# Rework of stage buffer pools, issue priorities and hand-over timing between the mixer and FFN stages of a two-layer fp32-split trunk kernel

A Trainium2 kernel in Tile, reviewed for correctness before it was run.

## The reference

~~~python
import jax, jax.numpy as jnp
from jax import lax
import numpy as np
D_MODEL = 1024
BATCH = 1
SEQ = 1024
DEPTH = 2
CHUNK = 64
POOL_WINDOWS = (2, 4, 8, 16)
POOL_GROUPS = len(POOL_WINDOWS)
D_POOL = D_MODEL // 2
POOL_GW = D_POOL // POOL_GROUPS
D_CONV = D_MODEL // 2
CONV_WIDTH = 31
D_IN_EVEN = D_POOL + 2 * D_CONV
D_MIX_EVEN = D_POOL + D_CONV
SGU_LEN = 2 * CHUNK
SGU_HEADS = 4
D_SGU = D_MODEL
SGU_HD = D_SGU // SGU_HEADS
D_FF = 2816
FFN_CONV_WIDTH = 3
N_EVEN = (DEPTH + 1) // 2
N_ODD = DEPTH // 2
EPS = 1e-6
kernel_name = "pool_conformer_sgu_convffn_hybrid"
def rms_norm(x, g):
    xf = x.astype(jnp.float32)
    y = xf * lax.rsqrt(jnp.mean(xf * xf, axis=-1, keepdims=True) + EPS)
    return (y * g.astype(jnp.float32)).astype(x.dtype)
def layer_norm(x, g, b):
    xf = x.astype(jnp.float32)
    mu = jnp.mean(xf, axis=-1, keepdims=True)
    xc = xf - mu
    var = jnp.mean(xc * xc, axis=-1, keepdims=True)
    y = xc * lax.rsqrt(var + EPS) * g.astype(jnp.float32) + b.astype(jnp.float32)
    return y.astype(x.dtype)
def causal_dwconv(x, w, b):
    k, c = w.shape
    y = lax.conv_general_dilated(
        x, w.astype(x.dtype)[:, None, :], window_strides=(1,), padding=[(k - 1, 0)],
        dimension_numbers=("NWC", "WIO", "NWC"), feature_group_count=c)
    return y + b.astype(x.dtype)
def multiscale_pool_residual(u):
    s = u.shape[1]
    uf = u.astype(jnp.float32)
    cs = jnp.pad(jnp.cumsum(uf, axis=1), ((0, 0), (1, 0), (0, 0), (0, 0)))
    pos = jnp.arange(s)
    outs = []
    for g, w in enumerate(POOL_WINDOWS):
        c = cs[:, :, g]
        lower = jnp.pad(c, ((0, 0), (w - 1, 0), (0, 0)))[:, :s]
        cnt = jnp.minimum(pos + 1, w).astype(jnp.float32)[None, :, None]
        outs.append((c[:, 1:] - lower) / cnt)
    pooled = jnp.stack(outs, axis=2)
    return (pooled - uf).astype(u.dtype)
def pool_conv_mixer(h, w_in, pool_w, pool_scale, conv_w, conv_b, cn_g, cn_b, w_out):
    bsz, s, _ = h.shape
    z = h @ w_in
    za = z[..., :D_POOL]
    zb_val = z[..., D_POOL:D_POOL + D_CONV]
    zb_gate = z[..., D_POOL + D_CONV:]
    pa = multiscale_pool_residual(za.reshape(bsz, s, POOL_GROUPS, POOL_GW))
    ya = jnp.einsum("bsgc,gcd->bsgd", pa, pool_w).reshape(bsz, s, D_POOL) * pool_scale
    gl = zb_val * jax.nn.sigmoid(zb_gate)
    yb = jax.nn.silu(layer_norm(causal_dwconv(gl, conv_w, conv_b), cn_g, cn_b))
    return jnp.concatenate([ya, yb], axis=-1) @ w_out
def sgu_mixer(h, w_in, vn_g, vn_b, w_s, b_s, w_out):
    bsz, s, _ = h.shape
    z = jax.nn.gelu(h @ w_in, approximate=False)
    u, v = jnp.split(z, 2, axis=-1)
    v = layer_norm(v, vn_g, vn_b)
    n = s // SGU_LEN
    v = v.reshape(bsz, n, SGU_LEN, SGU_HEADS, SGU_HD)
    mask = jnp.tril(jnp.ones((SGU_LEN, SGU_LEN), dtype=bool))
    ws = jnp.where(mask[None], w_s, jnp.zeros_like(w_s)).astype(v.dtype)
    sv = jnp.einsum("hqp,bnphd->bnqhd", ws, v) + b_s.T.astype(v.dtype)[None, None, :, :, None]
    return (u * sv.reshape(bsz, s, D_SGU)) @ w_out
def conv_ffn(h, w_up, conv_w, conv_b, w_down):
    z = causal_dwconv(h @ w_up, conv_w, conv_b)
    a, g = jnp.split(z, 2, axis=-1)
    return (jax.nn.silu(g) * a) @ w_down
def setup_inputs(seed: int = 0) -> dict:
    key = jax.random.key(seed)
    ks = iter(jax.random.split(key, 32))
    def nrm(shape, scale):
        return jax.random.normal(next(ks), shape, jnp.float32) * scale
    def gain(shape):
        return 1.0 + nrm(shape, 0.02)
    return {
        "x": nrm((BATCH, SEQ, D_MODEL), 1.0),
        "ev_w_in": nrm((N_EVEN, D_MODEL, D_IN_EVEN), D_MODEL ** -0.5),
        "ev_pool_w": nrm((N_EVEN, POOL_GROUPS, POOL_GW, POOL_GW), POOL_GW ** -0.5),
        "ev_pool_scale": gain((N_EVEN, D_POOL)),
        "ev_conv_w": nrm((N_EVEN, CONV_WIDTH, D_CONV), CONV_WIDTH ** -0.5),
        "ev_conv_b": nrm((N_EVEN, D_CONV), 0.02),
        "ev_cn_g": gain((N_EVEN, D_CONV)),
        "ev_cn_b": nrm((N_EVEN, D_CONV), 0.02),
        "ev_w_out": nrm((N_EVEN, D_MIX_EVEN, D_MODEL), D_MIX_EVEN ** -0.5),
        "od_w_in": nrm((N_ODD, D_MODEL, 2 * D_SGU), D_MODEL ** -0.5),
        "od_vn_g": gain((N_ODD, D_SGU)),
        "od_vn_b": nrm((N_ODD, D_SGU), 0.02),
        "od_w_s": nrm((N_ODD, SGU_HEADS, SGU_LEN, SGU_LEN), SGU_LEN ** -0.5),
        "od_b_s": nrm((N_ODD, SGU_HEADS, SGU_LEN), 0.02),
        "od_w_out": nrm((N_ODD, D_SGU, D_MODEL), D_SGU ** -0.5),
        "ffn_w_up": nrm((DEPTH, D_MODEL, 2 * D_FF), D_MODEL ** -0.5),
        "ffn_conv_w": nrm((DEPTH, FFN_CONV_WIDTH, 2 * D_FF), FFN_CONV_WIDTH ** -0.5),
        "ffn_conv_b": nrm((DEPTH, 2 * D_FF), 0.02),
        "ffn_w_down": nrm((DEPTH, D_FF, D_MODEL), D_FF ** -0.5),
        "mix_norm_g": gain((DEPTH, D_MODEL)),
        "ffn_norm_g": gain((DEPTH, D_MODEL)),
        "final_norm_g": gain((D_MODEL,)),
    }
def reference(x, ev_w_in, ev_pool_w, ev_pool_scale, ev_conv_w, ev_conv_b, ev_cn_g, ev_cn_b,
              ev_w_out, od_w_in, od_vn_g, od_vn_b, od_w_s, od_b_s, od_w_out,
              ffn_w_up, ffn_conv_w, ffn_conv_b, ffn_w_down,
              mix_norm_g, ffn_norm_g, final_norm_g):
    for l in range(DEPTH):
        h = rms_norm(x, mix_norm_g[l])
        i = l // 2
        if l % 2 == 0:
            x = x + pool_conv_mixer(h, ev_w_in[i], ev_pool_w[i], ev_pool_scale[i],
                                    ev_conv_w[i], ev_conv_b[i], ev_cn_g[i], ev_cn_b[i],
                                    ev_w_out[i])
        else:
            x = x + sgu_mixer(h, od_w_in[i], od_vn_g[i], od_vn_b[i], od_w_s[i], od_b_s[i],
                              od_w_out[i])
        x = x + conv_ffn(rms_norm(x, ffn_norm_g[l]), ffn_w_up[l], ffn_conv_w[l],
                         ffn_conv_b[l], ffn_w_down[l])
    return rms_norm(x, final_norm_g)
_first_inputs = setup_inputs
def setup_inputs(seed=0):
    import zlib
    import numpy as np
    out = dict(_first_inputs(seed))
    spreads = {}
    factors = {'ev_pool_scale': 4.755,
     'ev_conv_b': 3.378,
     'ev_cn_g': 5.334,
     'ev_cn_b': 6.501,
     'od_vn_g': 8.0,
     'od_vn_b': 8.0,
     'od_b_s': 5.919,
     'ffn_conv_b': 3.22,
     'mix_norm_g': 3.075,
     'ffn_norm_g': 3.156,
     'final_norm_g': 2.753}
    for name, (base, spread) in spreads.items():
        noise = np.random.default_rng([zlib.crc32(name.encode()), seed]).standard_normal(out[name].shape)
        drawn = base * np.exp(spread * noise) if base else spread * noise
        out[name] = __import__('jax').numpy.asarray(drawn.astype(out[name].dtype))
    for name, factor in factors.items():
        out[name] = (out[name] * factor).astype(out[name].dtype)
    return out
_drawn_inputs = setup_inputs
def setup_inputs(seed=0):
    import zlib
    import numpy as np
    out = dict(_drawn_inputs(seed))
    spreads = {}
    factors = {'ev_cn_g': 16.396,
     'ev_cn_b': 14.254,
     'od_vn_g': 42.027,
     'od_vn_b': 41.798,
     'od_b_s': 31.504,
     'final_norm_g': 20.642,
     'ev_pool_scale': 3.537,
     'ffn_conv_b': 3.458,
     'ffn_norm_g': 3.464}
    for name, (base, spread) in spreads.items():
        noise = np.random.default_rng([zlib.crc32(name.encode()), seed]).standard_normal(out[name].shape)
        drawn = base * np.exp(spread * noise) if base else spread * noise
        out[name] = __import__('jax').numpy.asarray(drawn.astype(out[name].dtype))
    for name, factor in factors.items():
        out[name] = (out[name] * factor).astype(out[name].dtype)
    return out
~~~

## The kernel before

This version passed the check below.

Parts that the change does not touch are left out, as marked.

~~~python
from contextlib import ExitStack, contextmanager, nullcontext
import numpy as np
import concourse.bass as bass
import concourse.tile as tile
from concourse import mybir
from concourse._compat import with_exitstack
from concourse.masks import make_identity
F32 = mybir.dt.float32
F32R = mybir.dt.float32r
BF16 = mybir.dt.bfloat16
AF = mybir.ActivationFunctionType
ALU = mybir.AluOpType
PSUM = bass.MemoryType.PSUM
P = 128
D = 1024
S = 1024
HS = S // 2
KT = D // P
DP = 512
WINDOWS = (2, 4, 8, 16)
CW = 31
DFF = 2816
NF = DFF // P
NB = 2
PAD = 32
NSIDE = (9, 6, 8, 12)
LEAD = 6
LN0 = (36, 10, 4)
LN1 = (8, 10, 5)
WARM = 9
N0LAG = (20, 33)
NORM_LAG = ((8, 10), (6, 5))
EPS = 1e-6
COLS = {}
_n = 0
for _name, _w in (
# ... lines 37 to 45 left out
    ("vn_b", KT),
    ("fconv_w", 2 * 3 * 2 * NF),
    ("fconv_b", 2 * 2 * NF),
):
    COLS[_name] = _n
    _n += _w
NCOLS = _n
@with_exitstack
def trunk_kernel(ctx: ExitStack, tc: tile.TileContext, a: dict, out: bass.AP):
    nc = tc.nc
    xT, cols_d = a["xT"], a["cols"]
    const = ctx.enter_context(tc.tile_pool(name="const", bufs=1))
    xpool = ctx.enter_context(tc.tile_pool(name="xpool", bufs=1))
    actp = ctx.enter_context(tc.tile_pool(name="actp", bufs=28))
    npool = ctx.enter_context(tc.tile_pool(name="npool", bufs=2))
    tiny = ctx.enter_context(tc.tile_pool(name="tiny", bufs=2))
    now = {}
    @contextmanager
    def stage(name, psum):
        with (
            tc.tile_pool(name=name, bufs=1, reuse_waits="tile") as mp,
            tc.tile_pool(name=f"ps_{name}", bufs=psum, space=PSUM, reuse_waits="tile") as pp,
        ):
            now.update(mp=mp, pp=pp)
            yield mp
    def ps(name):
        return now["pp"].tile([P, HS], F32, tag="pp", name=name)
    def ps2(name):
        return [ps(f"{name}_{h}") for h in range(2)]
    def width(h):
        return HS if h < 2 else HS // 2
    def half(h):
        lo = h * HS if h < 2 else HS + (h - 2) * HS // 2
        return slice(lo, lo + width(h))
    pend = []
    def later(n, fn):
        pend.append([n, fn])
    def tick(n=1):
        for p in pend:
            p[0] -= n
        while True:
            due = [p for p in pend if p[0] <= 0]
            if not due:
# ... lines 89 to 91 left out
    zero = const.tile([P, HS], BF16, name="zero")
    nc.vector.memset(zero, 0.0)
    ident = const.tile([P, P], F32, name="ident")
    make_identity(nc, ident)
    ones = const.tile([P, 1], F32, name="ones")
    nc.vector.memset(ones, 1.0)
    mean_c = const.tile([P, 1], F32, name="mean_c")
    nc.vector.memset(mean_c, 1.0 / DP)
    mhalf = const.tile([P, 4], F32, name="mhalf")
    nc.vector.memset(mhalf, -0.5)
    inv_cnt = const.tile([P, 16], F32, name="inv_cnt")
    for t in range(16):
        nc.gpsimd.memset(inv_cnt[:, t : t + 1], 1.0 / (t + 1))
    table = const.tile([P, 1], F32, name="table")
    nc.scalar.activation(table, ones, AF.Sigmoid)
    g0 = const.tile([P, KT], F32, name="g0")
    nc.scalar.dma_start(g0, cols_d[:, COLS["mix_g"] : COLS["mix_g"] + KT])
    cols = const.tile([P, NCOLS], F32, name="cols")
    def col(name, i):
        c = COLS[name] + i
        return cols[:, c : c + 1]
    def split(src, H, L, leng=None):
        made = nc.scalar.copy(H, src)
        (leng or nc.gpsimd).tensor_tensor(L, src, H.bitcast(F32), op=ALU.subtract)
        return made
    def load_split(src_ap, shape, name, leng=None):
        mp = now["mp"]
        raw = mp.tile(shape, F32, tag="wr", name=f"r_{name}", bufs=2)
        nc.sync.dma_start(raw, src_ap)
        H = mp.tile(shape, F32R, tag="wh", name=f"H_{name}", bufs=4)
        L = mp.tile(shape, F32R, tag="wh", name=f"L_{name}", bufs=4)
        split(raw, H, L, leng)
        return H, L
    def wtile(w_d, name, leng=None):
        return load_split(w_d, [P, KT, P], name, leng=leng)
    def mm3(outs, wH, wL, xs, first, last):
        for o, (xH, xL) in zip(outs, xs):
            nc.tensor.matmul(o, wH, xH, start=first, stop=False)
            nc.tensor.matmul(o, wH, xL, start=False, stop=False)
        for o, (xH, xL) in zip(outs, xs):
            nc.tensor.matmul(o, wL, xH, start=False, stop=last)
        tick(sum(o.shape[-1] for o in outs) / HS)
    def gemm_half(o, W, act, h, ks=range(KT)):
        for k in ks:
            mm3([o], W[0][:, k], W[1][:, k], [act[k][h]], k == 0, k == KT - 1)
    def gemm(W, act, name):
        pt = ps2(f"p_{name}")
        for k in range(KT):
            mm3(pt, W[0][:, k], W[1][:, k], act[k], k == 0, k == KT - 1)
        return pt
    def gemm_pair(Ws, act, name):
        pts = [[None, None] for _ in range(2)]
        for h in range(2):
            for i in range(2):
                pts[i][h] = ps(f"p_{name}{i}_{h}")
                gemm_half(pts[i][h], Ws[i], act, h)
        return pts
    def token_sums(st, srcs):
        for tb in range(srcs[0].shape[-1] // P):
            for i, s in enumerate(srcs):
                nc.tensor.matmul(
                    st[:, tb : tb + 1],
                    s[:, tb * P : (tb + 1) * P],
                    ones,
# ... lines 156 to 158 left out
    def rstd(st, n, scale, name):
        v = tiny.tile([P, n], F32, tag="v", name=f"v_{name}")
        nc.vector.tensor_scalar(v, st[:, :n], scale, EPS, op0=ALU.mult, op1=ALU.add)
        r = tiny.tile([P, n], F32, tag="r", name=f"r_{name}")
        nc.gpsimd.tensor_tensor(r, v, mhalf[:, :n], op=ALU.pow)
        return r
    def bcast(r, name):
        st = ps(f"bc_{name}")
        n = r.shape[-1]
        for tb in range(n):
            nc.tensor.matmul(
                st[:, tb * P : (tb + 1) * P],
                r[:, tb : tb + 1].broadcast_to([P, P]),
                ident,
                start=True,
                stop=True,
            )
        return st[:, : n * P]
    x = [xpool.tile([P, S], F32, name=f"x{k}") for k in range(KT)]
    class Norm:
# ... lines 179 to 181 left out
        def feed(self, k, h, eng=nc.vector):
            n = f"{self.name}{k}{h}"
            acc = self.acc[h]
            sq = self.pool.tile([P, width(h)], F32, tag=self.tags[eng in acc], name=f"sq_{n}", bufs=2)
            nc.scalar.activation(sq, x[k][:, half(h)], AF.Square)
            if eng in acc:
                eng.tensor_tensor(acc[eng], acc[eng], sq, op=ALU.add)
            else:
                acc[eng] = sq
        def apply(self, h, fn, d0, d1):
            n = f"{self.name}{h}"
            def stats():
                st = ps(f"st_{n}")
                token_sums(st, list(self.acc[h].values()))
                r = rstd(st, width(h) // P, 1.0 / D, n)
                later(d1, lambda: fn(h, bcast(r, n)))
            later(d0, stats)
        def to(self, act):
            def fn(h, rb):
                for k in range(KT):
                    hf = npool.tile([P, HS], F32, tag="hf", name=f"hf_{self.name}{k}{h}", bufs=3)
                    nc.vector.scalar_tensor_tensor(
                        hf, x[k][:, half(h)], col(self.g, self.off + k), rb, op0=ALU.mult, op1=ALU.mult
                    )
                    H, L = act_half(act, k, h)
                    split(hf, H, L, nc.vector if k % 2 == 0 else nc.gpsimd)
            return fn
    def new_act(n):
        return [[None, None] for _ in range(n)]
    def act_half(act, k, h):
        t = actp.tile([P, 2, HS], F32R, tag="act", name=f"act{k}{h}")
        act[k][h] = [t[:, i] for i in range(2)]
        return act[k][h]
    def out_proj(w_d, act, nxt, fin, name, order=range(KT)):
        for h in range(2):
            for m in range(KT):
                W = wtile(w_d[m], f"{name}{m}_{h}")
                o = ps(f"po_{name}{h}{m}")
                for i, k in enumerate(order):
                    mm3([o], W[0][:, k], W[1][:, k], [act[k][h]], i == 0, i == KT - 1)
                nc.vector.tensor_tensor(x[m][:, half(h)], o, x[m][:, half(h)], op=ALU.add)
                nxt.feed(m, h)
            nxt.apply(h, fin, *NORM_LAG[h])
    def put_set(sets, p, src, leng):
        t = actp.tile([P, 2, HS], F32R, tag="act", name="set")
        nc.scalar.copy(t[:, 0], src)
        leng.tensor_tensor(t[:, 1], src, t[:, 0].bitcast(F32), op=ALU.subtract)
        sets[p].append((t[:, 0], t[:, 1]))
    def new_sets():
        return {p: [] for p in range(1, 8)}
    UP_BUFS = {"raw": 4, "hl": 8, "z": 3}
    DOWN_BUFS = {"raw": 10, "S": 4, "hl": 7}
    def buf(tag, shape, dtype, name):
        return now["mp"].tile(shape, dtype, tag=tag, name=name, bufs=now["bufs"][tag])
    def hf_tile(name):
        return npool.tile([P, HS], F32, tag="hf", name=name, bufs=3)
    def matmul3(o, H, L, xH, xL, first, last):
        nc.tensor.matmul(o, H, xH, start=first, stop=False, skip_group_check=True)
        nc.tensor.matmul(o, H, xL, start=False, stop=False, skip_group_check=True)
        nc.tensor.matmul(o, L, xH, start=False, stop=last, skip_group_check=True)
    class Quad:
        def __init__(self, name, load, sets, evict):
            self.name, self.sets, self.evict = name, sets, evict
            self.load, self.a, self.sums = load, None, None
        def blocks(self):
            if self.a is None:
                self.a = self.load()
            return self.a
        def parts(self, src, name):
            t = buf("hl", [P, 2, 4 * P], F32R, f"w{name}_{self.name}")
            H, L = [t[:, i].rearrange("p (k c) -> p k c", c=P) for i in range(2)]
            nc.scalar.copy(H, src)
            nc.gpsimd.tensor_tensor(L, src, H.bitcast(F32), op=ALU.subtract)
            return H, L
        def operand(self, p):
            a11, a12, a21, a22 = self.blocks()
            if p == 5:
                s = buf("hl", [P, 2, 4 * P], F32, f"S_{self.name}")
                self.sums = [s[:, i].rearrange("p (k c) -> p k c", c=P) for i in range(2)]
                s1, s2 = self.sums
                nc.gpsimd.tensor_tensor(s1, a21, a22, op=ALU.add)
                nc.gpsimd.tensor_tensor(s2, s1, a11, op=ALU.subtract)
            if p == 7:
                s3, s4 = self.sums
                nc.gpsimd.tensor_tensor(s3, a11, a21, op=ALU.subtract)
                nc.gpsimd.tensor_tensor(s4, a12, s4, op=ALU.subtract)
            src = {1: a11, 2: a12, 4: a22}[p] if p in (1, 2, 4) else self.sums[{5: 0, 6: 1, 7: 0, 3: 1}[p]]
            return self.parts(src, p)
        def product(self, W, B, o, start):
            for k in range(4):
                matmul3(o, W[0][:, k], W[1][:, k], *B[k], start and k == 0, k == 3)
                tick()
        def bank(self, tag):
            return now["pq"].tile([P, HS], F32, tag=tag, name=f"{tag}_{self.name}")
        def copy_on(self, tag, src):
            o = self.bank(tag)
            if (tag, now["primed"].get(tag, 0)) in (("qb", 0), ("qb", 1), ("qe", 0), ("qe", 1)):
                now["primed"][tag] = now["primed"].get(tag, 0) + 1
                nc.tensor.matmul(o, zero[:, :P], zero, start=True, stop=True)
            nc.scalar.copy(o, src)
            return o
        def step(self, p):
            W, B = self.operand(p), self.sets[p]
            if p == 1:
                self.qa = self.bank("qa")
                self.product(W, B, self.qa, True)
                self.qb = self.copy_on("qb", self.qa)
            elif p == 5:
                self.qe = self.bank("qe")
                self.product(W, B, self.qe, True)
                self.s5 = hf_tile(f"s5_{self.name}")
                nc.scalar.copy(self.s5, self.qe)
            elif p == 6:
                self.product(W, B, self.qb, False)
                nc.vector.tensor_tensor(self.qe, self.qb, self.s5, op=ALU.add)
            elif p == 2:
                self.product(W, B, self.qa, False)
                self.evict(0, 0, self.qa)
            elif p == 7:
                self.product(W, B, self.qb, False)
                c22 = ps(f"c22_{self.name}")
                nc.vector.tensor_tensor(c22, self.qb, self.s5, op=ALU.add)
                self.evict(1, 1, c22)
            elif p == 3:
                self.product(W, B, self.qe, False)
                self.evict(0, 1, self.qe)
            else:
                self.product(W, B, self.qb, False)
                self.evict(1, 0, self.qb)
        def early(self):
            W = self.W = [None, None, None, None]
            a = self.blocks()
            o = [None, None]
            self.on = [None, None]
            for part in range(2):
                W[2 * part] = self.parts(a[2 * part], f"e{2 * part}")
                o[part] = self.bank("qa")
                self.product(W[2 * part], self.sets[1], o[part], True)
                self.on[part] = self.copy_on(("qb", "qe")[part], o[part])
            for part in range(2):
                W[2 * part + 1] = self.parts(a[2 * part + 1], f"e{2 * part + 1}")
                self.product(W[2 * part + 1], self.sets[2], o[part], False)
                self.evict(part, 0, o[part])
        def late(self):
            for part in range(2):
                for i, p in enumerate((5, 3)):
                    self.product(self.W[2 * part + i], self.sets[p], self.on[part], False)
                self.evict(part, 1, self.on[part])
    def run_quads(quads, n_early):
        for q in quads[:n_early]:
            q.early()
        for q in quads[:n_early]:
            q.late()
        n = len(quads)
        order = [(n_early, 1), (n_early, 5)]
        for i in range(n_early, n):
            order += [(i, 6), (i, 2), (i + 1, 1), (i, 7), (i, 3), (i + 1, 5), (i, 4)]
        for i, p in order:
            if i < n:
                quads[i].step(p)
    def first_sets(nxt, sets):
        b0, b1 = [], []
        n = nxt.name
        def minus(eng, o, one, two):
            eng.tensor_tensor(o, one, two, op=ALU.subtract)
        def others(k):
            last = k == 3
            b12, b22 = b1[k][:, 0], b1[k][:, 1]
            t1, b21 = b0[k][:, 0], b0[k][:, 1]
            minus(nc.vector, t1, b22, t1)
            put_set(sets, 6, t1, nc.vector)
            t4 = hf_tile(f"t4_{n}") if last else b21
            minus(nc.gpsimd, t4, b21, t1)
            put_set(sets, 4, t4, nc.gpsimd)
            t3 = hf_tile(f"t3_{n}") if last else b12
            minus(nc.gpsimd, t3, b22, b12)
            put_set(sets, 7, t3, nc.vector)
        def fn(h, rb):
            def norm(k, o):
                nc.vector.scalar_tensor_tensor(
                    o, x[k][:, half(h)], col(nxt.g, nxt.off + k), rb, op0=ALU.mult, op1=ALU.mult
                )
            for k in range(4):
                b = actp.tile([P, 2, HS], F32, tag="act", name=f"b{h}_{n}{k}")
                (b1 if h else b0).append(b)
                for i in range(2):
                    norm(k + 4 * i, b[:, i])
                if h == 0:
                    for i in range(2):
                        put_set(sets, 1 + i, b[:, i], (nc.vector, nc.gpsimd)[i])
                else:
                    put_set(sets, 3, b[:, 1], nc.gpsimd)
                    t1 = b0[k][:, 0]
                    minus(nc.vector, t1, b[:, 0], t1)
                    put_set(sets, 5, t1, nc.vector)
                    later(14 + 6 * k, lambda k=k: others(k))
        return fn
    NP = NF // 2
    EARLY = 2
    def up(layer, sets, hid_d):
        def load(j):
            def fn():
                raws = []
                for part in range(2):
                    r = buf("raw", [P, KT, P], F32, f"r_u{layer}_{part}_{j}")
                    nc.sync.dma_start(r, a["w_up"][layer, part * NF + j])
                    raws.append(r)
                return raws[0][:, :4], raws[0][:, 4:], raws[1][:, :4], raws[1][:, 4:]
            return fn
        def evict(j):
            z, edge, done = [None, None], [None, None], []
            def new_z(part):
                if part == 1 and j == EARLY - 1:
                    return [
                        npool.tile([P, HS], F32, tag="sq", name=f"z{part}{h}_{layer}_{j}", bufs=2) for h in range(2)
                    ]
                t = buf("z", [P, 2, HS], F32, f"z{part}_{layer}_{j}")
                return [t[:, h] for h in range(2)] + [t]
            def fn(part, h, src):
                f = part * NF + j
                w = [col("fconv_w", (layer * 3 + i) * 2 * NF + f) for i in range(3)]
                b = col("fconv_b", layer * 2 * NF + f)
                if z[part] is None:
                    z[part] = new_z(part)
                o = z[part][h]
                nc.scalar.activation(o, src, AF.Identity, bias=b, scale=w[2])
                for s in (1, 2):
                    nc.vector.scalar_tensor_tensor(
                        o[:, s:], src[:, : HS - s], w[2 - s], o[:, s:], op0=ALU.mult, op1=ALU.add
                    )
                done.append((part, h))
                if h == 0:
                    edge[part] = src[:, HS - 2 :]
                    if (part, 1) not in done:
                        e = tiny.tile([P, 2], F32, tag="edge", name=f"edge{part}{layer}_{j}", bufs=6)
                        nc.scalar.copy(e, edge[part])
                        edge[part] = e
                if (part, 0) in done and (part, 1) in done:
                    o, e = z[part][1], edge[part]
                    for i, c, t in ((0, 1, 1), (0, 0, 0), (1, 1, 0)):
                        oc = o[:, i : i + 1]
                        nc.scalar.activation(oc, e[:, c : c + 1], AF.Identity, bias=oc, scale=w[t])
                if len(done) == 4:
                    for h in range(2):
                        sg = ps(f"sg{layer}_{j}{h}")
                        nc.scalar.activation(sg, z[1][h], AF.Sigmoid)
                        nc.vector.tensor_tensor(sg, z[1][h], sg, op=ALU.mult)
                        nc.vector.tensor_tensor(z[0][h], z[0][h], sg, op=ALU.mult)
                    nc.sync.dma_start(hid_d[j], z[0][2])
            return fn
        run_quads([Quad(f"u{layer}_{j}", load(j), sets, evict(j)) for j in range(NF)], EARLY)
    def down(layer, hid_d, nxt, fin):
        A, B = [[None] * 4 for _ in range(2)]
        hid, s2, s3 = {}, {}, {}
        s3_d = [tc.dram_tile([P, HS], F32, name=f"s3_{layer}_{i}") for i in range(NP)]
        def hidden(i):
            if i not in hid:
                b = []
                for f in (2 * i, 2 * i + 1):
                    t = actp.tile([P, 2, HS], F32, tag="act", name=f"hid{layer}_{f}")
                    nc.sync.dma_start(t, hid_d[f])
                    b += [t[:, 1], t[:, 0]]
                hid[i] = b
            return hid[i]
        def raw(r, c, i):
            t = buf("raw", [P, HS], F32, f"d{r}{c}_{layer}_{i}")
            nc.sync.dma_start(t, a["w_down"][layer, r, c, i])
            return t
        def tt(eng, o, one, two, op=ALU.subtract):
            eng.tensor_tensor(o, one, two, op=op)
        def weights(p, i):
            if p in (1, 2, 4):
                src = raw(*{1: (0, 0), 2: (0, 1), 4: (1, 1)}[p], i)
            elif p == 7:
                src = buf("raw", [P, HS], F32, f"ds3_{layer}_{i}")
                nc.sync.dma_start(src, s3_d[i])
            else:
                src = buf("S", [P, HS], F32, f"s{p}_{layer}_{i}")
                if p == 5:
                    tt(nc.gpsimd, src, raw(1, 0, i), raw(1, 1, i), ALU.add)
                elif p == 6:
                    a11, a21 = raw(0, 0, i), raw(1, 0, i)
                    tt(nc.gpsimd, a11, a11, a21)
                    nc.sync.dma_start(s3_d[i], a11)
                    tt(nc.vector, src, raw(1, 1, i), a11)
                    s2[i] = src
                else:
                    tt(nc.gpsimd, src, raw(0, 1, i), s2.pop(i))
            t = buf("hl", [P, 2, HS], F32R, f"w{p}_{layer}_{i}")
            nc.scalar.copy(t[:, 0], src)
            tt(nc.gpsimd, t[:, 1], src, t[:, 0].bitcast(F32))
            return t[:, 0], t[:, 1]
        def operand(p, i):
            b11, b12, b21, b22 = hidden(i)
            if p == 5:
                tt(nc.vector, b11, b12, b11)
            elif p == 6:
                tt(nc.vector, b11, b22, b11)
            elif p == 7:
                tt(nc.vector, b12, b22, b12)
            elif p == 4:
                tt(nc.vector, b21, b21, b11)
            src = {1: b11, 5: b11, 6: b11, 3: b22, 7: b12, 2: b21, 4: b21}[p]
            s = {p: []}
            put_set(s, p, src, nc.vector)
            return s[p][0]
        def product(q, O, W, X, first, last):
            c = slice(q * P, (q + 1) * P)
            matmul3(O[q], W[0][:, c], W[1][:, c], *X, first, last)
            tick()
        def step(p, i):
            O, first = {1: (A, True), 6: (A, False), 7: (A, False), 5: (B, True), 3: (B, False), 2: (B, True)}[p]
            first = first and i == 0
            W, X = weights(p, i), operand(p, i)
            for q in range(4):
                if first:
                    O[q] = ps(f"p{p}_{layer}_{q}")
                product(q, O, W, X, first, i == NP - 1)
        def take(O, q, part, h, final=False):
            m = 2 * q + part
            xs = x[m][:, half(h)]
            nc.vector.tensor_tensor(xs, O[q], xs, op=ALU.add)
            if final:
                nxt.feed(m, h)
        def takes(O, part, h, final=False):
            for q in range(4):
                take(O, q, part, h, final)
        def two(p, r, after_p, after_r):
            for i in range(NP + 2):
                if i < NP:
# ... lines 512 to 517 left out
        def x12():
            takes(A, 0, 0)
        two(1, 5, lambda: takes(A, 0, 1), lambda: takes(B, 1, 0))
        two(6, 3, x12, lambda: takes(B, 0, 0, True))
        for i in range(NP):
            step(7, i)
# ... lines 524 to 526 left out
        takes(B, 0, 1, True)
        nxt.apply(0, fin, 5, 8)
        tail = NP - 3
        ops = []
        for i in range(NP):
            ops.append((weights(4, i), operand(4, i)))
            if i < tail:
                for q in range(4):
                    product(q, A, *ops[i], False, False)
        for q in range(4):
            for i in range(tail, NP):
                product(q, A, *ops[i], False, i == NP - 1)
            take(A, q, 1, 1, True)
        nxt.apply(1, fin, *NORM_LAG[1])
    def ffn(layer, sets, nxt, fin):
        hid_d = [tc.dram_tile([P, 2, HS], F32, name=f"hid{layer}_{j}") for j in range(NF)]
        with (
            tc.tile_pool(name=f"pq{layer}", bufs=2, space=PSUM, reuse_waits="tile") as pq,
            stage(f"up{layer}", 2),
        ):
            now.update(pq=pq, primed={}, bufs=UP_BUFS)
            up(layer, sets, hid_d)
        with stage(f"down{layer}", 8):
            now.update(bufs=DOWN_BUFS)
            down(layer, hid_d, nxt, fin)
            while pend and layer == NB - 1:
                tick()
    with stage("mix0", 8) as mp:
        pw = mp.tile([P, 4, P], F32, name="pw")
        gl = [mp.tile([P, PAD + S], F32, name=f"gl{c}") for c in range(4)]
        for c in range(4):
            nc.gpsimd.memset(gl[c][:, :PAD], 0.0)
        y = [[None, None] for _ in range(4)]
        def conv(c, h, acc):
            def src(k):
# ... lines 562 to 566 left out
            nc.scalar.activation(acc, src(CW - 1), AF.Identity, bias=col("conv_b", c), scale=w(CW - 1))
            side = None
            for k in range(NSIDE[c]):
                pr = mp.tile([P, HS], F32, tag="pr" if k else "side", name=f"pr{n}_{k}", bufs=2)
                nc.scalar.activation(pr, src(k), AF.Copy, scale=w(k))
                if side is None:
                    side = pr
                else:
                    nc.gpsimd.tensor_tensor(side, side, pr, op=ALU.add)
            for k in range(CW - 2, NSIDE[c] - 1, -1):
                yield nc.vector.scalar_tensor_tensor(acc, src(k), w(k), acc, op0=ALU.mult, op1=ALU.add)
            if h == 0:
                y[c][0] = mp.tile([P, HS], F32, tag="y", name=f"y{c}0", bufs=4)
            else:
                y[c][1] = gl[c][:, PAD + HS :]
            nc.vector.tensor_tensor(y[c][h], acc, side, op=ALU.add)
        def convs(a_, b_, lead=0):
            runs = [conv(*i, ps("pc%d%d" % i)) for i in (a_, b_)]
            for step in range(lead):
                ins = next(runs[0])
            with tc.issue_after(ins.ins) if lead else nullcontext():
                while runs:
                    runs = [r for r in runs if next(r, None) is not None]
        n0 = [Norm("mix_g", 0, "n0"), Norm("mix_g", 0, "n0", mp, ("side", "pr"))]
        h0 = new_act(KT)
        rb = [mp.tile([P, HS], F32, tag="y", name=f"rb{h}", bufs=4) for h in range(2)]
        warm = ps("warm")
        for i in range(WARM):
            nc.tensor.matmul(warm[:, :P], ident, ident, start=True, stop=True)
        first = []
        for h in range(2):
            src = a["ev_in"][4 + 4 * h]
            raw = mp.tile([P, KT, P], F32, tag="wr", name=f"r_first{h}", bufs=2)
            W = [mp.tile([P, KT, P], F32R, tag="wh", name=f"{i}_first{h}", bufs=4) for i in "HL"]
            first.append(W)
            step = 4 if h else 2
            for lo in range(0, KT, step):
                ks = slice(lo, lo + step)
                nc.sync.dma_start(raw[:, ks], src[:, ks])
                last_split = split(raw[:, ks], W[0][:, ks], W[1][:, ks], nc.vector)
                if not h:
                    for k in range(lo, lo + step):
                        nc.sync.dma_start(x[k][:, half(0)], xT[k * P : (k + 1) * P, half(0)])
            if h:
                for k in range(KT):
                    nc.sync.dma_start(x[k][:, half(1)], xT[k * P : (k + 1) * P, half(1)])
        nc.scalar.dma_start(cols, cols_d)
        nc.sync.dma_start(pw, a["pool_w"].rearrange("g c d -> c g d"))
        for h in range(2):
            for k in range(KT):
                xk, g = x[k][:, half(h)], g0[:, k : k + 1]
                H, L = act_half(h0, k, h)
                made = nc.scalar.activation(H, xk, AF.Copy, scale=g)
                nc.vector.scalar_tensor_tensor(L, xk, g, H.bitcast(F32), op0=ALU.mult, op1=ALU.subtract)
        p0 = []
# ... lines 622 to 625 left out
        for h in range(2):
            with tc.issue_after((made if h else last_split).ins):
                for k in range(KT):
                    n0[h].feed(k, h, nc.gpsimd if k % 2 and not h else nc.vector)
            n0[h].apply(h, have_rb, N0LAG[h], 3)
        def w_in(f):
            return wtile(a["ev_in"][f], f"win{f}")
# ... lines 633 to 643 left out
        def pool_group(g, delay):
# ... lines 645 to 647 left out
            pa = actp.tile([P, S], F32, tag="act", name=f"pa{g}")
            for h in range(2):
                u = npool.tile([P, n], F32, tag="hf", name=f"u{g}{h}", bufs=3)
# ... lines 651 to 656 left out
                while width < w:
                    t = npool.tile([P, n], F32, tag="acc", name=f"s{g}{h}_{width}")
# ... lines 659 to 667 left out
            def mix():
# ... lines 669 to 671 left out
                H, L = [actp.tile([P, S], F32R, tag="act", name=f"ya{i}{g}") for i in "HL"]
# ... lines 673 to 679 left out
        def ln(h, d):
            acc = None
            def center():
# ... lines 683 to 686 left out
                for c in range(4):
                    nc.vector.tensor_tensor(y[c][h], y[c][h], mb, op=ALU.subtract)
                    if c == 0:
                        acc = npool.tile([P, HS], F32, tag="acc", name=f"lacc{h}")
                        nc.scalar.activation(acc, y[c][h], AF.Square)
                    else:
                        sq = npool.tile([P, HS], F32, tag="sq", name=f"lsq{c}{h}", bufs=2)
# ... lines 694 to 701 left out
            def swish(r):
                rb = bcast(r, f"ln{h}")
                for c in range(4):
# ... lines 705 to 707 left out
                    sg = npool.tile([P, HS], F32, tag="hf", name=f"ysg{c}{h}", bufs=3)
                    nc.scalar.activation(sg, yt, AF.Sigmoid, bias=b)
                    nc.vector.scalar_tensor_tensor(yt, yt, b, sg, op0=ALU.add, op1=ALU.mult)
                    H, L = act_half(yb, c, h)
                    split(yt, H, L, nc.vector if c % 2 == 0 else nc.gpsimd)
            later(d[0], center)
        n1 = Norm("ffn_g", 0, "n1")
        h1 = new_sets()
        to_h1 = first_sets(n1, h1)
        def wout(m, ks, name):
            src = a["ev_out"][m : m + 2, :, ks].rearrange("m p k c -> p m k c")
            return load_split(src, [P, 2, 4, P], name)
        def out_ya():
            for m in range(KT):
                if m % 2 == 0:
                    W = wout(m, slice(0, 4), f"evoa{m}")
# ... lines 724 to 726 left out
                for h in range(2):
                    nc.vector.tensor_tensor(x[m][:, half(h)], pt[h], x[m][:, half(h)], op=ALU.add)
        def out_yb(h):
            for m in range(KT):
                if m % 2 == 0:
                    W = wout(m, slice(4, 8), f"evob{m}{h}")
                o = ps(f"pob{m}{h}")
                for k in range(4):
                    mm3([o], W[0][:, m % 2, k], W[1][:, m % 2, k], [yb[k][h]], k == 0, k == 3)
                nc.vector.tensor_tensor(x[m][:, half(h)], o, x[m][:, half(h)], op=ALU.add)
                n1.feed(m, h)
            n1.apply(h, to_h1, *NORM_LAG[h])
        p0 += gemm_pair(first, h0, "vg0")
        val_gate(1)
        convs((0, 0), (0, 1))
        pool_group(3, 40)
        val_gate(2)
        convs((1, 0), (1, 1))
# ... lines 745 to 752 left out
        out_ya()
        ln(1, LN1)
        out_yb(0)
        out_yb(1)
    n2 = Norm("mix_g", KT, "n2")
    h2 = new_act(KT)
    ffn(0, h1, n2, n2.to(h2))
    with stage("mix1", 8) as mp:
        bias = mp.tile([P, KT, P], F32, name="bias")
        ws = mp.tile([P, 4, P], F32, name="ws")
        def spatial_weights():
            bs = mp.tile([P, 4, P], F32, tag="wr", name="bs", bufs=2)
            nc.sync.dma_start(ws, a["wsT"])
            nc.sync.dma_start(bs, a["b_s"].partition_broadcast(P))
            nc.gpsimd.affine_select(
                out=ws, in_=ws, pattern=[[0, 4], [1, P]], compare_op=ALU.is_ge, fill=0.0, base=0,
                channel_multiplier=-1,
            )
# ... lines 771 to 774 left out
            for j in range(KT):
                q = slice(j // 2 * P, (j // 2 + 1) * P)
                nc.vector.scalar_tensor_tensor(
                    bias[:, j], pt[:, q], col("vn_b", j), bs[:, j // 2], op0=ALU.mult, op1=ALU.add
                )
        u = []
        def evict_u(j, pt):
            ut = actp.tile([P, S], F32, tag="act", name=f"ut{j}")
            for h in range(2):
                nc.scalar.activation(ut[:, half(h)], pt[h], AF.Gelu)
            u.append(ut)
        Ws = [wtile(a["od_u"][j], f"odu{j}") for j in range(2)]
        for j, pt in enumerate(gemm_pair(Ws, h2, "odu")):
            evict_u(j, pt)
        later(8, spatial_weights)
        for j in range(2, KT):
            evict_u(j, gemm(wtile(a["od_u"][j], f"odu{j}"), h2, f"odu{j}"))
        v = [[None, None] for _ in range(2)]
        def gate_in(h):
            for ch in range(2):
                pts = [ps(f"pv{h}{ch}_{i}") for i in range(4)]
                for k2 in range(4):
                    src = a["od_in"][k2 * 2 * P : (k2 + 1) * 2 * P, D + ch * HS : D + (ch + 1) * HS]
                    H, L = load_split(src.rearrange("(k p) c -> p k c", p=P), [P, 2, HS], f"wv{h}{ch}{k2}")
# ... lines 799 to 808 left out
                vt = mp.tile([P, 4, HS], F32, tag="v", name=f"v{h}{ch}", bufs=3)
# ... lines 810 to 812 left out
            st = tiny.tile([P, 4, 2, 6], F32, tag="bst", name=f"bst{h}", bufs=1)
            mv = tiny.tile([P, 4, 2], F32, tag="bmv", name=f"bmv{h}", bufs=1)
# ... lines 815 to 818 left out
            ve = tiny.tile([P, 4], F32, tag="v", name=f"ve{h}")
            nc.vector.tensor_scalar(ve, mv[:, :, 1], 1.0, EPS, op0=ALU.mult, op1=ALU.add)
            vr = tiny.tile([P, 4], F32, tag="r", name=f"vr{h}")
# ... lines 822 to 829 left out
        def spatial(h, j):
# ... lines 831 to 840 left out
            H, L = act_half(uv, j, h)
# ... lines 842 to 852 left out
    n4 = Norm("fin_g", 0, "n4")
    def final(h, rb):
        def store(k):
            xk = x[k][:, half(h)]
# ... lines 857 to 870 left out
def kernel(**inputs):
# ... lines 872 to 905 left out
    aps = {
        k: nc.dram_tensor(f"in_{k}", v.shape, mybir.dt.from_np(v.dtype), kind="ExternalInput").ap()
        for k, v in arrays.items()
    }
    out = nc.dram_tensor("outT", (D, S), F32, kind="ExternalOutput").ap()
# ... lines 911 to 916 left out
~~~

## The change

The change aims to remove idle time at the stage boundaries. Each stage now opens one pool per buffer tag in a chosen order, so that a later stage's first buffers fall on memory that the previous stage frees early. The first FFN quads' weights are prepared ahead in `ready`, and critical evictions and statistics are raised with `tc.high_priority`. Normalised activations are produced at a set pace, one subtraction in the down projection moves from product 4 to product 2, and the last two hidden-state stores are issued behind the first down-projection weight loads.

~~~diff
--- before.py
+++ after.py
@@ -23,8 +23,11 @@
 NF = DFF // P
 NB = 2
 PAD = 32
 NSIDE = (9, 6, 8, 12)
+MIX_BUFS = {"wr": 2, "wh": 4}
+UP_BUFS = {"hl": 8, "raw": 4, "z": 3}
+DOWN_BUFS = {"S": 4, "raw": 11, "hl": 7}
 LEAD = 6
 LN0 = (36, 10, 4)
 LN1 = (8, 10, 5)
 WARM = 9
@@ -60,15 +63,22 @@
     npool = ctx.enter_context(tc.tile_pool(name="npool", bufs=2))
     tiny = ctx.enter_context(tc.tile_pool(name="tiny", bufs=2))
     now = {}
     @contextmanager
-    def stage(name, psum):
-        with (
-            tc.tile_pool(name=name, bufs=1, reuse_waits="tile") as mp,
-            tc.tile_pool(name=f"ps_{name}", bufs=psum, space=PSUM, reuse_waits="tile") as pp,
-        ):
-            now.update(mp=mp, pp=pp)
+    def stage(name, psum, bufs):
+        with ExitStack() as st:
+            pools = {
+                tag: st.enter_context(tc.tile_pool(name=f"{name}_{tag}", bufs=n, reuse_waits="tile"))
+                for tag, n in bufs.items()
+            }
+            mp = st.enter_context(tc.tile_pool(name=name, bufs=1, reuse_waits="tile"))
+            pp = st.enter_context(tc.tile_pool(name=f"ps_{name}", bufs=psum, space=PSUM, reuse_waits="tile"))
+            now.update(mp=mp, pp=pp, pools=pools)
             yield mp
+    def buf(tag, shape, dtype, name):
+        return now["pools"][tag].tile(shape, dtype, tag=tag, name=name)
+    def sooner(n):
+        return tc.high_priority(offset=n)
     def ps(name):
         return now["pp"].tile([P, HS], F32, tag="pp", name=name)
     def ps2(name):
         return [ps(f"{name}_{h}") for h in range(2)]
@@ -114,13 +124,11 @@
         made = nc.scalar.copy(H, src)
         (leng or nc.gpsimd).tensor_tensor(L, src, H.bitcast(F32), op=ALU.subtract)
         return made
     def load_split(src_ap, shape, name, leng=None):
-        mp = now["mp"]
-        raw = mp.tile(shape, F32, tag="wr", name=f"r_{name}", bufs=2)
+        raw = buf("wr", shape, F32, f"r_{name}")
         nc.sync.dma_start(raw, src_ap)
-        H = mp.tile(shape, F32R, tag="wh", name=f"H_{name}", bufs=4)
-        L = mp.tile(shape, F32R, tag="wh", name=f"L_{name}", bufs=4)
+        H, L = [buf("wh", shape, F32R, f"{i}_{name}") for i in "HL"]
         split(raw, H, L, leng)
         return H, L
     def wtile(w_d, name, leng=None):
         return load_split(w_d, [P, KT, P], name, leng=leng)
@@ -192,20 +200,23 @@
             n = f"{self.name}{h}"
             def stats():
                 st = ps(f"st_{n}")
                 token_sums(st, list(self.acc[h].values()))
-                r = rstd(st, width(h) // P, 1.0 / D, n)
+                with sooner(300):
+                    r = rstd(st, width(h) // P, 1.0 / D, n)
                 later(d1, lambda: fn(h, bcast(r, n)))
             later(d0, stats)
-        def to(self, act):
+        def to(self, act, pace):
             def fn(h, rb):
-                for k in range(KT):
+                def one(k):
                     hf = npool.tile([P, HS], F32, tag="hf", name=f"hf_{self.name}{k}{h}", bufs=3)
                     nc.vector.scalar_tensor_tensor(
                         hf, x[k][:, half(h)], col(self.g, self.off + k), rb, op0=ALU.mult, op1=ALU.mult
                     )
                     H, L = act_half(act, k, h)
                     split(hf, H, L, nc.vector if k % 2 == 0 else nc.gpsimd)
+                for k in range(KT):
+                    later(pace[h] * k, lambda k=k: one(k))
             return fn
     def new_act(n):
         return [[None, None] for _ in range(n)]
     def act_half(act, k, h):
@@ -228,12 +239,8 @@
         leng.tensor_tensor(t[:, 1], src, t[:, 0].bitcast(F32), op=ALU.subtract)
         sets[p].append((t[:, 0], t[:, 1]))
     def new_sets():
         return {p: [] for p in range(1, 8)}
-    UP_BUFS = {"raw": 4, "hl": 8, "z": 3}
-    DOWN_BUFS = {"raw": 10, "S": 4, "hl": 7}
-    def buf(tag, shape, dtype, name):
-        return now["mp"].tile(shape, dtype, tag=tag, name=name, bufs=now["bufs"][tag])
     def hf_tile(name):
         return npool.tile([P, HS], F32, tag="hf", name=name, bufs=3)
     def matmul3(o, H, L, xH, xL, first, last):
         nc.tensor.matmul(o, H, xH, start=first, stop=False, skip_group_check=True)
@@ -307,28 +314,33 @@
                 self.evict(0, 1, self.qe)
             else:
                 self.product(W, B, self.qb, False)
                 self.evict(1, 0, self.qb)
+        def ready(self):
+            with sooner(1000):
+                a = self.blocks()
+                self.W = {i: self.parts(a[i], f"e{i}") for i in (0, 2, 1, 3)}
         def early(self):
-            W = self.W = [None, None, None, None]
-            a = self.blocks()
-            o = [None, None]
+            W, o = self.W, [None, None]
             self.on = [None, None]
             for part in range(2):
-                W[2 * part] = self.parts(a[2 * part], f"e{2 * part}")
                 o[part] = self.bank("qa")
                 self.product(W[2 * part], self.sets[1], o[part], True)
-                self.on[part] = self.copy_on(("qb", "qe")[part], o[part])
+                with sooner(200):
+                    self.on[part] = self.copy_on(("qb", "qe")[part], o[part])
             for part in range(2):
-                W[2 * part + 1] = self.parts(a[2 * part + 1], f"e{2 * part + 1}")
                 self.product(W[2 * part + 1], self.sets[2], o[part], False)
-                self.evict(part, 0, o[part])
+                with sooner(200):
+                    self.evict(part, 0, o[part])
         def late(self):
             for part in range(2):
                 for i, p in enumerate((5, 3)):
                     self.product(self.W[2 * part + i], self.sets[p], self.on[part], False)
-                self.evict(part, 1, self.on[part])
+                with sooner(200):
+                    self.evict(part, 1, self.on[part])
     def run_quads(quads, n_early):
+        for q in quads[:n_early]:
+            q.ready()
         for q in quads[:n_early]:
             q.early()
         for q in quads[:n_early]:
             q.late()
@@ -378,8 +390,9 @@
         return fn
     NP = NF // 2
     EARLY = 2
     def up(layer, sets, hid_d):
+        stores = []
         def load(j):
             def fn():
                 raws = []
                 for part in range(2):
@@ -426,12 +439,16 @@
                         sg = ps(f"sg{layer}_{j}{h}")
                         nc.scalar.activation(sg, z[1][h], AF.Sigmoid)
                         nc.vector.tensor_tensor(sg, z[1][h], sg, op=ALU.mult)
                         nc.vector.tensor_tensor(z[0][h], z[0][h], sg, op=ALU.mult)
-                    nc.sync.dma_start(hid_d[j], z[0][2])
+                    if j < NF - 2:
+                        nc.sync.dma_start(hid_d[j], z[0][2])
+                    else:
+                        stores.append(lambda: nc.sync.dma_start(hid_d[j], z[0][2]))
             return fn
         run_quads([Quad(f"u{layer}_{j}", load(j), sets, evict(j)) for j in range(NF)], EARLY)
-    def down(layer, hid_d, nxt, fin):
+        return stores
+    def down(layer, hid_d, nxt, fin, stores):
         A, B = [[None] * 4 for _ in range(2)]
         hid, s2, s3 = {}, {}, {}
         s3_d = [tc.dram_tile([P, HS], F32, name=f"s3_{layer}_{i}") for i in range(NP)]
         def hidden(i):
@@ -444,9 +461,13 @@
                 hid[i] = b
             return hid[i]
         def raw(r, c, i):
             t = buf("raw", [P, HS], F32, f"d{r}{c}_{layer}_{i}")
-            nc.sync.dma_start(t, a["w_down"][layer, r, c, i])
+            made = nc.sync.dma_start(t, a["w_down"][layer, r, c, i])
+            if stores and i == 2:
+                with tc.issue_after(made.ins):
+                    while stores:
+                        stores.pop(0)()
             return t
         def tt(eng, o, one, two, op=ALU.subtract):
             eng.tensor_tensor(o, one, two, op=op)
         def weights(p, i):
@@ -478,13 +499,13 @@
             elif p == 6:
                 tt(nc.vector, b11, b22, b11)
             elif p == 7:
                 tt(nc.vector, b12, b22, b12)
-            elif p == 4:
-                tt(nc.vector, b21, b21, b11)
             src = {1: b11, 5: b11, 6: b11, 3: b22, 7: b12, 2: b21, 4: b21}[p]
             s = {p: []}
             put_set(s, p, src, nc.vector)
+            if p == 2:
+                tt(nc.vector, b21, b21, b11)
             return s[p][0]
         def product(q, O, W, X, first, last):
             c = slice(q * P, (q + 1) * P)
             matmul3(O[q], W[0][:, c], W[1][:, c], *X, first, last)
@@ -499,11 +520,12 @@
                 product(q, O, W, X, first, i == NP - 1)
         def take(O, q, part, h, final=False):
             m = 2 * q + part
             xs = x[m][:, half(h)]
-            nc.vector.tensor_tensor(xs, O[q], xs, op=ALU.add)
-            if final:
-                nxt.feed(m, h)
+            with sooner(100):
+                nc.vector.tensor_tensor(xs, O[q], xs, op=ALU.add)
+                if final:
+                    nxt.feed(m, h)
         def takes(O, part, h, final=False):
             for q in range(4):
                 take(O, q, part, h, final)
         def two(p, r, after_p, after_r):
@@ -541,18 +563,17 @@
     def ffn(layer, sets, nxt, fin):
         hid_d = [tc.dram_tile([P, 2, HS], F32, name=f"hid{layer}_{j}") for j in range(NF)]
         with (
             tc.tile_pool(name=f"pq{layer}", bufs=2, space=PSUM, reuse_waits="tile") as pq,
-            stage(f"up{layer}", 2),
+            stage(f"up{layer}", 2, UP_BUFS),
         ):
-            now.update(pq=pq, primed={}, bufs=UP_BUFS)
-            up(layer, sets, hid_d)
-        with stage(f"down{layer}", 8):
-            now.update(bufs=DOWN_BUFS)
-            down(layer, hid_d, nxt, fin)
+            now.update(pq=pq, primed={})
+            stores = up(layer, sets, hid_d)
+        with stage(f"down{layer}", 8, DOWN_BUFS):
+            down(layer, hid_d, nxt, fin, stores)
             while pend and layer == NB - 1:
                 tick()
-    with stage("mix0", 8) as mp:
+    with stage("mix0", 8, MIX_BUFS) as mp:
         pw = mp.tile([P, 4, P], F32, name="pw")
         gl = [mp.tile([P, PAD + S], F32, name=f"gl{c}") for c in range(4)]
         for c in range(4):
             nc.gpsimd.memset(gl[c][:, :PAD], 0.0)
@@ -595,10 +616,10 @@
             nc.tensor.matmul(warm[:, :P], ident, ident, start=True, stop=True)
         first = []
         for h in range(2):
             src = a["ev_in"][4 + 4 * h]
-            raw = mp.tile([P, KT, P], F32, tag="wr", name=f"r_first{h}", bufs=2)
-            W = [mp.tile([P, KT, P], F32R, tag="wh", name=f"{i}_first{h}", bufs=4) for i in "HL"]
+            raw = buf("wr", [P, KT, P], F32, f"r_first{h}")
+            W = [buf("wh", [P, KT, P], F32R, f"{i}_first{h}") for i in "HL"]
             first.append(W)
             step = 4 if h else 2
             for lo in range(0, KT, step):
                 ks = slice(lo, lo + step)
@@ -734,9 +755,9 @@
                 for k in range(4):
                     mm3([o], W[0][:, m % 2, k], W[1][:, m % 2, k], [yb[k][h]], k == 0, k == 3)
                 nc.vector.tensor_tensor(x[m][:, half(h)], o, x[m][:, half(h)], op=ALU.add)
                 n1.feed(m, h)
-            n1.apply(h, to_h1, *NORM_LAG[h])
+            n1.apply(h, to_h1, *((4, 4), NORM_LAG[1])[h])
         p0 += gemm_pair(first, h0, "vg0")
         val_gate(1)
         convs((0, 0), (0, 1))
         pool_group(3, 40)
@@ -755,14 +776,14 @@
         out_yb(0)
         out_yb(1)
     n2 = Norm("mix_g", KT, "n2")
     h2 = new_act(KT)
-    ffn(0, h1, n2, n2.to(h2))
-    with stage("mix1", 8) as mp:
+    ffn(0, h1, n2, n2.to(h2, (2, 1)))
+    with stage("mix1", 8, MIX_BUFS) as mp:
         bias = mp.tile([P, KT, P], F32, name="bias")
         ws = mp.tile([P, 4, P], F32, name="ws")
         def spatial_weights():
-            bs = mp.tile([P, 4, P], F32, tag="wr", name="bs", bufs=2)
+            bs = buf("wr", [P, 4, P], F32, "bs")
             nc.sync.dma_start(ws, a["wsT"])
             nc.sync.dma_start(bs, a["b_s"].partition_broadcast(P))
             nc.gpsimd.affine_select(
                 out=ws, in_=ws, pattern=[[0, 4], [1, P]], compare_op=ALU.is_ge, fill=0.0, base=0,
~~~

## The check

The check is the build for the chip, then a run in the instruction-level simulator with its race detector on. The run must end, and the outputs must be finite and agree with the reference within bounds. The ways it can end:

A. it passes
B. a data race: two accesses to the same memory (SBUF, PSUM or DRAM) that nothing orders, a PSUM bank conflict among them
C. a semaphore race: a wait that different increments can meet, or an increment or clear that is not ordered with a wait and can change what the wait sees
D. deadlock or hang: instructions wait on each other for ever, whether the build finds the cycle, the simulator stops, or the run times out
E. NaN or inf turns up in an output or on the way
F. wrong values: finite, but they differ from the reference by more than the check allows
G. a read of memory that was never written or still holds another tile's data, or an access out of bounds
H. the build refuses the kernel: no space, an operand or instruction that the hardware rules do not allow, or a check of the builder such as low-precision accumulation
I. the chip stops the program with an error

## The review, before the run

**Deferred stores (least trusted).** For `j >= NF - 2`, `stores.append(lambda: nc.sync.dma_start(hid_d[j], z[0][2]))` runs inside `down`, after the `z` pool's context has closed.
- Closure: `j` and `z` belong to one `evict(j)` call, so there is no late binding. `z[0][2]` exists because part 0 always takes the three-element form.
- Slots: `z` has 3. While quad 21 runs, `z0_20`, `z0_21` and `z1_21` are live and `z1_20` is already dead. That is exactly 3.
- DRAM order: the stores are traced at the first `raw(..., 2)`, in step (1,2). `hidden(10)`, which loads rows 20 and 21, comes at step (1,10). The read follows the write in trace order and is tracked.
- Memory, in KiB per partition: up has hl 0–32, raw 32–48, z 48–60. Down has S 0–8, raw 8–30, hl 30–58. The stores wait on the third down `raw` load, whose pool overlaps only up's `hl`. Down's `hl` overlaps `z` and must wait for the stores, but the `raw` loads need no down `hl` tile. There is no cycle.
- Remaining doubt: this is safe only if a tile's release counts accessors traced after its pool exits.

**SBUF space.** Down grows from 56 to 58 KiB, still below up's 60. Splitting tags into pools leaves the mix stages' totals alone. `mp` is now empty in up and down, which should cost nothing.

**Paced `Norm.to`.** `gemm_half` reads `act[k][h]` at trace time, so a late `one(k)` would leave `None` there.
- Half 0: statistics at tick 5, broadcast at 13, `one(7)` at 27. The down tail gives 8·4 + 4·3 = 44 ticks.
- Half 1: `one(k)` at 6 + 5 + k = 11 + k. `gemm_pair` first reads `act[k][1]` at tick 16 + k. Every k has 5 ticks to spare.
- `rb` now lives longer. In down, A's four banks plus the statistics and broadcast banks make 6 of 8. In mix1, four `pts` plus two also make 6.

**Earlier n1 half 0.** With (4, 4), sets 1 and 2 are built at tick 8 of the 32 in `out_yb(1)`. About 12 act tiles join the 4 live `yb` tiles, within 28. `early` still finds set 1 complete. Sets 5 and 3 fill at tick 11 of up, and `late` starts at tick 32.

**`ready`.** Two quads × four `parts` make 8 `hl` tiles for 8 slots, and two `raw` tiles each make 4 of 4. All eight weights stay live until `late`, as before. Quad 2's first `hl` tile is traced after `late`. The dict keys 0–3 match the indexing in `early` and `late`.

**Priorities.** `sooner` changes only order among ready work. First writes within a tag keep code order, and code order is feasible for each tag, so it adds no slot cycle. Tile still emits the data waits.

**Subtraction moved to p == 2.** `b11` is last changed at p == 6, and product 2 runs after `two(6, 3, ...)`, so `b21 - b11` has the same value. `put_set` reads `b21` before the in-place write, a tracked write-after-read. The tile holding `b11` and `b12` is freed sooner, easing act slots: about 11 + 3 + 8 in the tail, under 28.

**PSUM.** `copy_on` still primes the first two `qb` and `qe` tiles. The early quads hold both, so each slot is primed. By the Trainium skill's PSUM page, ScalarE writes leave the accumulate bits alone, so later seeded accumulation holds. No new access by an unsuitable engine appears.

**Numerics and shapes.** The arithmetic and dtypes are unchanged. `bs` takes half of a `wr` slot, as before.

The layout (`raw` at 11 ending below 32 KiB, exactly two deferred stores) fits the constraints closely, and the closed-pool access is the one doubt no line settles.

A 73%, B 4%, C 1%, D 9%, E 1%, F 2%, G 4%, H 6%, I 0%.
Forecast: A.

## The result

The version passed the check. It also gave the right result on a Trainium2 chip.

## Why

The simulator pass, with its race detector on, and the right result on the chip settle that the orderings hold together. No run leaves out a single part, so each slip below is worked from the code and was not run.

**Deferred stores.** In code order the third `raw(0, 0, i)` load of `down` comes first. The two stores follow it under `with tc.issue_after(made.ins):`. The reads of rows 20 and 21 come later, in `hidden(10)`. All go through tracked tiles, so the reads wait for the writes. A trigger index that is never reached would have left both rows of `hid_d` unwritten before they are read.

The closure binds one `evict(j)` call, so `j` and `z` are the right ones. While the last quad evicts, the two `z0` tiles awaiting their stores and `z1_21` need a slot each. That is all of `"z": 3`.

**Pool order.** Tiles of `hl`, `raw` and `z` take 4 KiB per partition in `UP_BUFS`, so the pools span 32, 16 and 12 KiB. In `DOWN_BUFS` they are 8 KiB of `S`, 22 of `raw` and 28 of `hl`. If both stages start at one base, down's `raw` lies at 8 to 30 KiB, wholly inside up's `hl`. The load ahead of the stores then needs nothing that `z` holds.

Had that load's slot fallen on one of the two deferred `z0` tiles, the load, first in code order, would wait for that tile to be released. The release would wait for the stores, and the stores are placed behind the load. That is a deadlock.

**Paced activations.** `gemm_half` fetches `act[k][h]` when it is traced, so `one(k)` must already have run. For half 0 the last `one(k)` falls on tick 5 + 8 + 14 = 27, and `down` still ticks 44 times after `nxt.apply(0, fin, 5, 8)`. For half 1 it falls on tick 11 + k, and `gemm_pair` first wants it after 16 + k. The margin is 5 ticks for every k. With a pace of 2 for half 1, k = 6 would be due at tick 23 and wanted after 22. `mm3` would then unpack `None`, and the kernel would not be built.

**`ready`.** Two quads make eight `hl` tiles for eight slots and four `raw` tiles for four. The first `hl` tile of the next quad comes after `late` in code order, once the holders' last readers are traced. With `EARLY = 3`, the ninth `hl` tile would be wanted inside the third `ready`. Its holders are read last in `late`, which stands after that. The ninth tile would wait for readers that stand after it in code order, so code order alone would no longer give it a slot.

**Earlier first norm.** With lag (4, 4), sets 1 and 2 are built at tick 8 of the 32 in `out_yb(1)`. Sets 5 and 3 are built at tick 11 of the up stage, and `late` reads them from tick 32.

**Moved subtraction.** `b11` is last rewritten at p == 6. `put_set` copies `b21` before `tt(nc.vector, b21, b21, b11)` overwrites it, so products 2 and 4 see the same values as before. Placed ahead of `put_set`, the subtraction would have given product 2 the wrong operand.

**PSUM seeds.** The first two `qb` and the first two `qe` tiles still get the zero matmul with `start=True` before `nc.scalar.copy(o, src)`, and the new `with sooner(200):` wraps both instructions together.

**Not settled.** The runs do not show by which rule a tile of a closed pool stays held until a later access. They show that this use was accepted, raced with nothing and gave right values. Nor do they show whether the change is faster. The body of `two` and the lines that call product 2 are left out, so their place in code order is inferred.

## On a chip

Here the chip run gave the right result, so nothing is left open for that run. In general, the Trainium skill's PSUM page says of the accumulate bits that an earlier kernel left in PSUM that they persist across kernels and that ScalarE writes do not change them. In the code, the zero matmul in `copy_on` sets the bits for the seeded banks, so this kernel does not depend on what it inherits there.

## The review in hindsight

The forecast was right. The deciding step was the memory table for the deferred stores: "the `raw` loads need no down `hl` tile. There is no cycle." It placed down's `raw` inside up's `hl` and so ruled out a loop that the new `issue_after` could have closed. The tick counts for the paced activations ("Every k has 5 ticks to spare") closed the other serious risk with numbers.

One step was thinner than the rest. On priorities the review says "code order is feasible for each tag, so it adds no slot cycle". That rests on code order being feasible for each tag, and the review counts slots for some of the tags only. No count was made for the rest. The build that passed answers it; the argument does not.

The review also named correctly what no printed line settles, the access to a tile after its pool has closed, and kept its doubt there in proportion.

## What to carry to other kernels

When an instruction is deferred past the end of a stage, lay out both stages' pools in bytes and check that whatever it is queued behind does not wait for the memory the deferred instruction still holds. When production is spread over ticks, compare for every index the tick at which the value is made with the tick at which the consumer is traced. When weights are prepared ahead, count the tiles held until their last reader against the slots of the tag: eight of eight passed here.
